# A change to a kernel

A Trainium2 kernel in raw Bass. Each change is traced through the code before it is run; then its result is given, and at the end why.

## The inputs

From the reference program:

~~~python
D_MODEL = 1024
BATCH = 1
SEQ = 1024
DEPTH = 2
CHUNK = 64
Q_BLOCK = 128
RMS_EPS = 1e-6
N_BUCKETS = 32
MAX_DISTANCE = 128
A_HEADS = 4
A_HEAD_DIM = 64
A_V_DIM = 2 * A_HEAD_DIM
A_WIDTH = A_HEADS * A_V_DIM
B_HEADS = 8
B_HEAD_DIM = 64
B_WIDTH = B_HEADS * B_HEAD_DIM
IDX_HEADS = 8
IDX_DIM = 64
TOPK_MAX = 256
BIAS_HEADS = A_HEADS + B_HEADS
L0_WIDTH = A_WIDTH + B_WIDTH
L0_SIZES = (A_HEADS * 2 * A_HEAD_DIM, A_HEADS * 2 * A_HEAD_DIM, A_WIDTH,
            B_WIDTH, B_HEAD_DIM, B_HEAD_DIM,
            IDX_HEADS * IDX_DIM, IDX_DIM, IDX_HEADS,
            L0_WIDTH)
L0_COLS = sum(L0_SIZES)
C_HEADS = 16
C_NOPE = 64
C_ROPE = 32
C_V = 64
Q_LORA = 384
KV_LORA = 256
C_WIDTH = C_HEADS * C_V
ROPE_THETA = 10000.0
L1_SIZES = (Q_LORA, KV_LORA, C_ROPE, C_WIDTH)
L1_COLS = sum(L1_SIZES)
N_EVEN = (DEPTH + 1) // 2
N_ODD = DEPTH // 2
DEPTH_2 = 1
HEAD_DIM = 64
MIX_WIDTH = D_MODEL
ATTN_WIDTH = MIX_WIDTH // 2
FOURIER_WIDTH = MIX_WIDTH - ATTN_WIDTH
Q_PER_KV = 4
def setup_inputs(seed=0):
    out = dict(first_inputs(seed))
    for name, value in second_inputs(seed + 1).items():
        if name != "x":
            out[name + "_2"] = value
    return out
def setup_inputs(seed=0):
    import zlib
    import numpy as np
    out = dict(_drawn_inputs(seed))
    spreads = {}
    factors = {'e_norm': 3.543,
     'e_lam_k1': 5.14,
     'e_lam_q2': 5.408,
     'e_subln': 7.591,
     'o_norm': 8.0,
     'o_q_norm': 8.0,
     'o_kv_norm': 8.0,
     'final_norm': 2.769,
     'rel_bias_2': 4.604,
     'b_ada_2': 3.554,
     'norm_mix_g_2': 8.0,
     'norm_ffn_g_2': 8.0,
     'b_fourier_2': 8.0,
     'q_norm_g_2': 8.0,
     'k_norm_g_2': 8.0,
     'sink_2': 8.0}
    for name, (base, spread) in spreads.items():
        noise = np.random.default_rng([zlib.crc32(name.encode()), seed]).standard_normal(out[name].shape)
        drawn = base * np.exp(spread * noise) if base else spread * noise
        out[name] = __import__('jax').numpy.asarray(drawn.astype(out[name].dtype))
    for name, factor in factors.items():
        out[name] = (out[name] * factor).astype(out[name].dtype)
    return out
~~~

## The kernel

This version passes the check below. Parts that the changes do not touch are left out, as marked.

~~~python
import math
from contextlib import ExitStack
import numpy as np
import concourse.bass as bass
from concourse import mybir
F32 = mybir.dt.float32
F32R = mybir.dt.float32r
I32 = mybir.dt.int32
U32 = mybir.dt.uint32
ALU = mybir.AluOpType
ACT = mybir.ActivationFunctionType
AX = mybir.AxisListType
P = 128
SEQ = 1024
D = 1024
NB = SEQ // P
KD = D // P
# ... lines 18 to 31 left out
class Core:
    def __init__(self, nc, ctx):
        self.nc, self.ctx = nc, ctx
        self.scope = ctx
        self.taken = []
    def sb(self, name, shape, dtype=F32):
        return self.scope.enter_context(self.nc.sbuf_tensor(name, shape, dtype))
    def sem(self, name):
        self.taken.append(self.nc.alloc_semaphore(name=name))
# ... lines 41 to 49 left out
class Chain:
    def __init__(self, core, name):
        self.sem, self.n, self.eng = core.sem(name), 0, None
# ... lines 53 to 58 left out
def rows(ap):
    return ap.rearrange("(k p) n -> p k n", p=P)
def tables_stage(k, a, t):
    nc = k.nc
    with ExitStack() as scope:
# ... lines 64 to 79 left out
        block = scope.enter_context(nc.Block())
# ... lines 81 to 103 left out
        def _(e):
# ... lines 105 to 113 left out
            for i in range(2):
                nc.vector.tensor_tensor_reduce(out=lamp[:, i, :], in0=lamv[:, 2 * i, :], in1=lamv[:, 2 * i + 1, :],
                                               scale=1.0, scalar=0.0, op0=ALU.mult, op1=ALU.add,
# ... lines 117 to 120 left out
def norm_stage(k, tag, t, src, gain, hT, ndim=D, keep=None, mod=None, copy_d=None):
    nc = k.nc
    kc = ndim // P
    with ExitStack() as scope:
        k.scope = scope
        from_dram = keep is None
# ... lines 127 to 136 left out
        per = min(4, kc)
        parts = [(c, min(per, kc - c)) for c in range(0, kc, per)]
        NG = len(parts)
        block = scope.enter_context(nc.Block())
        @block.sync
        def _(sp):
# ... lines 143 to 146 left out
            if copy_d is not None:
# ... lines 148 to 163 left out
        def _(e):
# ... lines 165 to 170 left out
            if mod is not None:
                link(nc.vector.scalar_tensor_tensor(gcol[:], mod[0], 1.0, gcol[:], ALU.add, ALU.mult))
            def move(b):
                for i, (c, n) in enumerate(parts):
# ... lines 175 to 177 left out
                    last = nc.vector.tensor_tensor(
                        dst, t.ps[:, g % 4, 0:n * P].rearrange("p (c n) -> p c n", n=P),
                        gcol[:, c:c + n].unsqueeze(2).broadcast_to([P, n, P]), ALU.mult)
                    if mod is not None:
                        link(last)
                        last = nc.vector.tensor_tensor(dst, dst, mod[1][:, c:c + n].unsqueeze(2).broadcast_to([P, n, P]), ALU.add)
# ... lines 184 to 201 left out
class Strip:
    def __init__(self, kind, n, loads, put):
        self.kind, self.n, self.loads, self.put = kind, n, loads, put
        self.groups = n // P * 2 if kind == "T" else NB
class Projection:
    def __init__(self, k, tag, t, hT, kc, strips, wbuf, banks):
        self.k, self.t, self.hT, self.kc, self.strips, self.w, self.banks = k, t, hT, kc, strips, wbuf, banks
        self.w_in = k.sems(f"{tag}_win", 2)
        self.made = k.sem(f"{tag}_made")
        self.put = k.sem(f"{tag}_put")
        self.first = [sum(s.groups for s in strips[:i]) for i in range(len(strips) + 1)]
        self.loaded = []
        seen = [0, 0]
        for i, s in enumerate(strips):
            seen[i % 2] += 16 * len(s.loads)
            self.loaded.append(seen[i % 2])
    def sp(self, e):
        for i, s in enumerate(self.strips):
            if i >= 2:
                e.wait_ge(self.made, self.first[i - 1])
            for c, ap in s.loads:
                e.dma_start(self.w[i % 2][:, :, c:c + ap.shape[1]], rows(ap)).then_inc(self.w_in[i % 2], 16)
    def pe(self, e):
        nc, hT = self.k.nc, self.hT
        for i, s in enumerate(self.strips):
            e.wait_ge(self.w_in[i % 2], self.loaded[i])
            w = self.w[i % 2]
            for j in range(s.groups):
                g = self.first[i] + j
# ... lines 231 to 243 left out
    def act(self, e):
        for i, s in enumerate(self.strips):
            for j in range(s.groups):
                g = self.first[i] + j
                e.wait_ge(self.made, g + 1)
                s.put(e, j, self.t.ps[:, self.banks[g % len(self.banks)], 0:512 if s.kind == "T" else s.n]).then_inc(self.put, 1)
def put_T(nc, dst, c0=0):
    def put(e, j, ps):
        return nc.scalar.activation(dst[:, c0 + j // 2, (j % 2) * 512:(j % 2 + 1) * 512], ps, ACT.Copy)
    return put
def put_K(nc, dst, c0=0, c1=None):
    def put(e, j, ps):
        return nc.scalar.activation(dst[:, j, c0:c1], ps, ACT.Copy)
    return put
def put_padded(nc, dst):
    def put(e, j, ps):
        s = slice((j % 2) * 512, (j % 2 + 1) * 512)
        nc.scalar.activation(dst[0:64, 0, s], ps[0:64, :], ACT.Copy)
        return nc.scalar.activation(dst[64:128, 1, s], ps[64:128, :], ACT.Copy)
    return put
class GateSpill:
    def __init__(self, k, tag, gate_d):
        self.nc = k.nc
        self.tile = [k.sb(f"{tag}_g{i}", [P, 512]) for i in range(2)]
        self.ready = k.sem(f"{tag}_gready")
        self.stored = k.sems(f"{tag}_gst", 2)
        self.gate_d = gate_d
# ... lines 271 to 276 left out
            e.wait_ge(self.ready, n + 1)
            return self.nc.scalar.nop()
        return put
    def pool(self, e):
        for n in range(2 * NB):
            strip, j = n // NB, n % NB
            e.wait_ge(self.ready, n + 1)
            e.dma_start(self.gate_d[j * P:(j + 1) * P, strip * 512:(strip + 1) * 512],
                        self.tile[n % 2][:]).then_inc(self.stored[n % 2], 16)
        for i in range(2):
            e.wait_ge(self.stored[i], 16 * NB)
class Map:
    def __init__(self, lhsT, rhs, width, adds, sink=None, stage=None):
        self.lhsT, self.rhs, self.width, self.adds, self.sink, self.stage = lhsT, rhs, width, adds, sink, stage
class Unit:
    def __init__(self, block, maps, values, out, last, after=None):
        self.block, self.maps, self.values, self.out, self.last, self.after = block, maps, values, out, last, after
# ... lines 294 to 300 stand in the diff
        for u, unit in enumerate(units):
            self.vfirst.append(n)
            n += len(unit.maps)
            two += len(unit.maps) == 2
            self.joins.append(two)
            self.unit_of += [u] * len(unit.maps)
        self.width = max(u.maps[0].width for u in units)
        sb, sem = k.sb, k.sem
        self.p = [sb(f"{tag}_p{i}", [P, self.width]) for i in range(4)]
        self.pT = [sb(f"{tag}_pT{i}", [P, 4 * P]) for i in range(2)]
        self.mixT = sb(f"{tag}_mixT", [P, turns, P])
        self.stat = sb(f"{tag}_stat", [P, 6, 8])
        self.y = [sb(f"{tag}_y{i}", [P, D]) for i in range(2)]
        self.qk = sem(f"{tag}_scores")
        self.mx = sem(f"{tag}_max")
        self.pr = sem(f"{tag}_probs")
        self.ready = sem(f"{tag}_joined")
        self.tr = sem(f"{tag}_turned")
        self.trm = sem(f"{tag}_turned_moved")
        self.av = sem(f"{tag}_summed")
        self.ov = sem(f"{tag}_out_moved")
        self.mixed = sem(f"{tag}_mixed")
        self.ft = sem(f"{tag}_end_made")
        self.fm = sem(f"{tag}_end_moved")
        self.yr = sem(f"{tag}_y_done")
# ... lines 326 to 332 stand in the diff
            g += len(u.groups)
        self.gfirst.append(g)
        self.nturn = (turns + 3) // 4
        self.nend = self.nturn + 2
    def S(self, v):
        return self.t.ps[:, 2 * (v % 2):2 * (v % 2) + 2, :].rearrange("p b n -> p (b n)")
    def pe_scores(self, e, u, only=None):
        nc = self.k.nc
        for i, m in enumerate(self.units[u].maps):
            if only is not None and i != only:
                continue
            v = self.vfirst[u] + i
            if self.q_ready:
                self.q_ready(e, u, v)
            if v >= 2:
                e.wait_ge(self.pr, v - 1)
            S = self.S(v)
# ... lines 350 to 353 left out
    def pe_turn(self, e, u):
        nc, unit, v = self.k.nc, self.units[u], self.vfirst[u]
# ... lines 356 to 359 left out
        for i, (c, n) in enumerate(unit.groups):
            g = self.gfirst[u] + i
            if g >= 2:
                e.wait_ge(self.trm, g - 1)
            for j in range(n):
                last = nc.tensor.transpose(self.t.ps[:, 4 + g % 2, j * P:(j + 1) * P],
                                           self.p[v % 4][:, (c + j) * P:(c + j + 1) * P], self.t.ident[:])
            last.then_inc(self.tr, 1)
    def pe_sum(self, e, u):
        nc, unit = self.k.nc, self.units[u]
        if u:
            e.wait_ge(self.ov, u)
        O = self.t.ps[:, 6, 0:unit.out.shape[1]]
        for i, (c, n) in enumerate(unit.groups):
            g = self.gfirst[u] + i
            e.wait_ge(self.trm, g + 1)
            for j in range(n):
# ... lines 377 to 423 stand in the diff
                    e.wait_ge(self.tr, g + 1)
                    if g >= 2:
                        e.wait_ge(self.av, g - 1)
                    nc.scalar.activation(self.pT[g % 2][:, 0:n * P], t.ps[:, 4 + g % 2, 0:n * P],
                                         ACT.Copy).then_inc(self.trm, 1)
            if nxt is not None:
                for i, m in enumerate(self.units[nxt].maps):
                    v = self.vfirst[nxt] + i
                    s = slice(v % 8, v % 8 + 1)
                    e.wait_ge(self.mx, v + 1)
                    if v >= 4:
                        e.wait_ge(self.tr, self.gfirst[self.unit_of[v - 4] + 1])
                    if m.sink is not None:
                        nc.scalar.activation(self.stat[:, 4, s], m.sink, ACT.Exp, bias=self.stat[:, 1, s])
# ... lines 438 to 456 stand in the diff
        def scores(u, only):
            for i, m in enumerate(self.units[u].maps):
                if i != only:
                    continue
                v = self.vfirst[u] + i
                s = slice(v % 8, v % 8 + 1)
                e.wait_ge(self.qk, v + 1)
                S, top, far = self.S(v), st[:, 0, s], None
                def add_max(c, tile):
                    part = S[:, c:c + tile.shape[1]]
                    return nc.vector.tensor_tensor_reduce(out=part, in0=part, in1=tile, scale=1.0, scalar=-3.0e38,
                                                          op0=ALU.add, op1=ALU.max, accum_out=top)
                if m.adds[0][1] is None:
                    c = m.adds[0][0]
                    link(nc.vector.memset(S[0:CHUNK, c:c + CHUNK], NEG))
                    link(nc.vector.reduce_max(top, S[:, 0:m.width], AX.X))
                elif len(m.adds) == 2:
# ... lines 474 to 476 left out
                else:
                    if m.adds[0][0]:
                        far = st[:, 4, s]
                        link.note(nc.vector.reduce_max(far, S[:, 0:m.adds[0][0]], AX.X))
                    link(add_max(*m.adds[0]))
                if far is not None:
                    nc.vector.tensor_scalar(st[:, 1, s], top, far, -self.scale, ALU.max, ALU.mult).then_inc(self.mx, 1)
                elif m.sink is not None:
                    link(nc.vector.tensor_scalar(top, top, self.scale, m.sink, ALU.mult, ALU.max))
                    nc.vector.tensor_scalar(st[:, 1, s], top, -1.0, None, ALU.mult).then_inc(self.mx, 1)
                else:
                    nc.vector.tensor_scalar(st[:, 1, s], top, -self.scale, None, ALU.mult).then_inc(self.mx, 1)
        def join(u):
            v, two = self.vfirst[u], len(self.units[u].maps) == 2
            s = slice(v % 8, v % 8 + 1)
            e.wait_ge(self.pr, v + len(self.units[u].maps))
            if two:
# ... lines 494 to 496 left out
                w = self.units[u].maps[0].width
# ... lines 498 to 500 left out
            elif self.units[u].maps[0].sink is not None:
                link(nc.vector.tensor_tensor(st[:, 2, s], st[:, 2, s], st[:, 4, s], ALU.add))
            link(nc.vector.reciprocal(st[:, 5, u % 8:u % 8 + 1], st[:, 2, s]))
        def out(u):
            e.wait_ge(self.av, self.gfirst[u + 1])
            dv = self.units[u].out.shape[1]
            nc.vector.tensor_scalar(self.units[u].out, self.t.ps[:, 6, 0:dv],
                                    st[:, 5, u % 8:u % 8 + 1], None, ALU.mult).then_inc(self.ov, 1)
            if self.units[u].after:
                e.wait_ge(self.ov, u + 1)
                self.units[u].after(e)
            if self.units[u].last and self.mix_end:
                e.wait_ge(self.ov, u + 1)
                self.mix_end(e, self.units[u].block)
        for far, nxt, cur, _ in self.steps():
            two = nxt is not None and len(self.units[nxt].maps) == 2
            if two:
                join(nxt)
            if far is not None:
                scores(far, 0)
            if nxt is not None and not two:
                join(nxt)
            if cur is not None:
                b = self.units[cur].block
                if b >= 2 and self.units[cur - 1].last:
                    e.wait_ge(self.fm, (b - 1) * self.nend)
                out(cur)
            if far is not None and len(self.units[far].maps) == 2:
                scores(far, 1)
    def pool(self, e, b):
        e.wait_ge(self.fm, (b + 1) * self.nend)
        self.add_end(e, b, self.y[b % 2]).then_inc(self.yr, 1)
        e.wait_ge(self.yr, b + 1)
    def store(self, e, b, dst):
        e.wait_ge(self.yr, b + 1)
        e.dma_start(dst[b * P:(b + 1) * P, :], self.y[b % 2][:]).then_inc(self.yst[b % 2], 16)
    def stored(self, e):
        for i in range(2):
            e.wait_ge(self.yst[i], 16 * (NB // 2))
def offset_bias(tensor_ap, heads, first, n):
    return bass.AP(tensor_ap.tensor, heads[0] * P * REL_LEN + REL_ZERO - first,
# ... lines 542 to 549 left out
def layer0(k, a, t):
    nc = k.nc
    with ExitStack() as persist:
# ... lines 553 to 560 left out
        with ExitStack() as proj:
            k.scope = proj
            hT = k.sb("l0_hT", [P, KD, SEQ])
            norm_stage(k, "n0", t, a["x"][0], a["e_norm"][0], hT)
            layer0_project(k, a, t, proj, hT, qaT, kaT, va, qbT, kbz, vw, sel)
        layer0_attend(k, a, t, qaT, kaT, va, qbT, kbz, vw, sel)
def layer0_project(k, a, t, scope, hT, qaT, kaT, va, qbT, kbz, vw, sel):
    nc = k.nc
    k.scope = scope
    w = [k.sb(f"l0_w{i}", [P, KD, 512]) for i in range(2)]
# ... lines 571 to 575 left out
    early = Projection(k, "l0e", t, hT, KD, [
# ... lines 577 to 581 left out
        block = s.enter_context(nc.Block())
# ... lines 583 to 599 left out
    late = Projection(k, "l0l", t, hT, KD, [
# ... lines 601 to 612 left out
        block = s.enter_context(nc.Block())
# ... lines 614 to 664 left out
def layer0_attend(k, a, t, qaT, kaT, va, qbT, kbz, vw, sel):
    nc = k.nc
    with ExitStack() as scope:
        k.scope = scope
        bias = k.sb("l0_bias", [P, 12, 2 * P])
        wo = k.sb("l0_wo", [P, KD, D])
# ... lines 671 to 677 left out
        w_in, b_in, biased = k.sem("l0_wo_in"), k.sem("l0_bias_in"), k.sem("l0_bias_ready")
# ... lines 679 to 684 left out
        units = []
        for b in range(NB):
# ... lines 687 to 689 left out
            for h in range(A_HEADS):
                maps = [Map(qz[h % 2][m][:], kaT[:, h, 0:w], w, [near(h, b)]) for m in range(2)]
                units.append(Unit(b, maps, lambda c, h=h: va[:, c, h * A_V:(h + 1) * A_V],
                                  mix[:, h * A_V:(h + 1) * A_V], False,
                                  lambda e, b=b, h=h: after_a(e, b, h)))
            for h in range(B_HEADS):
                adds = [near(A_HEADS + h, b)]
                if b in SEL_AT:
                    adds.append((0, sel[:, SEL_AT[b]:SEL_AT[b] + w]))
                c0 = A_HEADS * A_V + h * B_DIM
                units.append(Unit(b, [Map(qbT[:, h // 2, q], kbz[:, h % 2, 0:w], w, adds)],
# ... lines 701 to 703 left out
        def q_ready(e, u, v):
# ... lines 705 to 708 left out
        def squares(e, b, h):
            part = t.mix[b % 2][:, h * A_V:(h + 1) * A_V]
            at.link(nc.vector.tensor_tensor_reduce(out=sq[:], in0=part, in1=part, scale=1.0, scalar=0.0,
                                                   op0=ALU.mult, op1=ALU.add, accum_out=ms[:, 0, h:h + 1]))
        def norm_a(e, b):
# ... lines 714 to 722 left out
            if b == 0:
                e.wait_ge(w_in, 32)
                link(V.tensor_scalar(subln[:], subln[:], 1.0 - LAM_INIT, None, ALU.mult))
            for h in range(A_HEADS):
                part = t.mix[b % 2][:, h * A_V:(h + 1) * A_V]
                last = V.scalar_tensor_tensor(part, part, y[:, h:h + 1], subln[:], ALU.mult, ALU.mult)
            last.then_inc(normed, 1)
        def after_a(e, b, h):
            squares(e, b, h)
            if h == A_HEADS - 1:
                norm_a(e, b)
        def gate_mix(e, b):
            e.wait_ge(g_in, 16 * (b + 1))
            e.wait_ge(normed, b + 1)
            e.wait_ge(at.ov, len(units) // NB * (b + 1))
            mix = t.mix[b % 2]
            nc.gpsimd.tensor_tensor(mix[:], mix[:], G[:], ALU.mult).then_inc(at.mixed, 1)
            e.wait_ge(at.mixed, b + 1)
        def add_end(e, b, y):
# ... lines 742 to 748 stand in the diff
            e.dma_start(bias[:, :, :], offset_bias(t.rel1_d, range(12), P, 2 * P)).then_inc(b_in, 16)
            e.dma_start(subln[:], a["e_subln"].broadcast_to([P, A_V])).then_inc(w_in, 16)
            e.dma_start(wo[:], rows(a["e_w_o"][0])).then_inc(w_in, 16)
            for b in range(NB):
                if b:
                    e.wait_ge(at.mixed, b)
                e.dma_start(G[:], t.gate_d[b * P:(b + 1) * P, :]).then_inc(g_in, 16)
                if b >= 2:
                    e.wait_ge(at.yr, b - 1)
                e.dma_start(xb[b % 2][:], a["x"][0][b * P:(b + 1) * P, :]).then_inc(x_in[b % 2], 16)
                if b:
                    at.store(e, b - 1, t.x1_d)
            at.store(e, NB - 1, t.x1_d)
            at.stored(e)
        @block.tensor
        def _(e):
            at.pe(e)
# ... lines 766 to 773 left out
            at.dve(e)
        @block.gpsimd
        def _(e):
            for i in range(2):
                for m in range(2):
                    nc.gpsimd.memset(qz[i][m][64 * (1 - m):64 * (1 - m) + 64, :], 0.0).then_inc(zeroed, 1)
            e.wait_ge(zeroed, 4)
            def stage(b, h):
                for m in range(2):
                    n = 2 * (A_HEADS * b + h) + m
                    if n >= 4:
                        e.wait_ge(at.qk, staged_map(n - 4) + 1)
                    nc.gpsimd.tensor_copy(qz[h % 2][m][64 * m:64 * m + 64, :],
                                          qaT[64 * m:64 * m + 64, h, b * P:(b + 1) * P]).then_inc(staged, 1)
                e.wait_ge(staged, n + 1)
            for b in range(NB):
                for h in range(A_HEADS):
# ... lines 791 to 797 stand in the diff
    nc = k.nc
    with ExitStack() as persist:
        k.scope = persist
        kT = k.sb("l1_kT", [C_DIM, C_HEADS, SEQ])
        v = k.sb("l1_v", [P, NB, C_HEADS * C_V])
        with ExitStack() as latents:
            k.scope = latents
            lat = k.sb("l1_lat", [P, NB, Q_LORA + KV_LORA + C_ROPE])
            with ExitStack() as proj:
                k.scope = proj
                hT = k.sb("l1_hT", [P, KD, SEQ])
                norm_stage(k, "n1", t, t.x1_d, a["o_norm"][0], hT)
                layer1_project(k, a, t, proj, hT, lat)
            k.scope = latents
            qlT = k.sb("l1_qlT", [P, Q_LORA // P, SEQ])
            klT = k.sb("l1_klT", [P, KV_LORA // P, SEQ])
            norm_stage(k, "nq", t, None, a["o_q_norm"][0], qlT, Q_LORA, lat[:, :, 0:Q_LORA])
# ... lines 815 to 817 left out
def layer1_project(k, a, t, scope, hT, lat):
    nc = k.nc
    k.scope = scope
    w = [k.sb(f"l1_w{i}", [P, KD, 512]) for i in range(2)]
# ... lines 822 to 824 left out
    pr = Projection(k, "l1", t, hT, KD, [
# ... lines 826 to 831 left out
        block = s.enter_context(nc.Block())
# ... lines 833 to 844 left out
def layer1_heads(k, a, t, lat, qlT, klT, kT, v):
    nc, ps = k.nc, t.ps
    HALF = C_ROPE // 2
    KQ, KK = Q_LORA // P, KV_LORA // P
    with ExitStack() as scope:
# ... lines 850 to 865 left out
        block = scope.enter_context(nc.Block())
        @block.sync
        def _(e):
# ... lines 869 to 874 left out
            e.dma_start(wq[:], rows(a["o_w_uq"][0])).then_inc(wq_in, 16)
# ... lines 876 to 881 left out
        def _(e):
# ... lines 883 to 904 left out
            def project(b):
                for i in range(NQ):
                    group(lambda c: qlT[:, c, b * P:(b + 1) * P], lambda c: wq[:, c, i * 512:(i + 1) * 512], KQ, 512)
            project(0)
            for b in range(NB):
                if b + 1 < NB:
                    project(b + 1)
# ... lines 912 to 923 left out
        def _(e):
            g = 0
            for i in range(NK):
                h, half = i // 2 * 2, slice(i % 2 * 512, i % 2 * 512 + 512)
                e.wait_ge(made, g + 1)
                nc.scalar.activation(kT[0:C_NOPE, h, half], ps[0:64, g % 4, :], ACT.Copy)
                nc.scalar.activation(kT[0:C_NOPE, h + 1, half], ps[64:128, g % 4, :], ACT.Copy).then_inc(moved, 1)
                g += 1
            for i in range(NV):
                e.wait_ge(made, g + 1)
                nc.scalar.activation(v[:, i // 2, i % 2 * 512:i % 2 * 512 + 512], ps[:, g % 4, :], ACT.Copy).then_inc(moved, 1)
                g += 1
            def project(b):
# ... lines 937 to 939 left out
                for i in range(NQ):
                    e.wait_ge(made, g + 1)
                    nc.scalar.activation(qtok[b % 2][:].rearrange("p h n -> p (h n)")[:, i * 512:(i + 1) * 512],
                                         ps[:, g % 4, :], ACT.Copy).then_inc(moved, 1)
                    g += 1
            project(0)
            for b in range(NB):
                if b + 1 < NB:
                    project(b + 1)
                if b >= 2:
                    e.wait_ge(stored[b % 2], 16 * (b // 2))
                for i in range(4):
                    e.wait_ge(qturn, 4 * b + i + 1)
                    nc.scalar.activation(qT[b % 2][:, 4 * i:4 * i + 4, :].rearrange("p h n -> p (h n)"),
                                         ps[0:C_DIM, 4 + i, :], ACT.Copy).then_inc(qmoved, 1)
# ... lines 955 to 979 left out
class Modulation:
    PARTS = 16
    def __init__(self, k, a, t):
        self.nc, self.t, self.W = k.nc, t, a["w_ada_2"][0]
        self.n = 6 * D // self.PARTS
        self.steps = self.PARTS * KD // 2
        self.w = [k.sb(f"ada_w{i}", [P, 2, self.n]) for i in range(2)]
        self.acc = k.sb("ada_acc", [P, self.n])
        self.c = k.sb("ada_c", [P, KD])
        self.c_dram = a["c_2"][0]
        self.c_in, self.silu, self.w_in = k.sem("ada_c_in"), k.sem("ada_silu"), k.sems("ada_in", 2)
        self.done, self.out, self.ops = k.sem("ada_done"), k.sem("ada_out"), 0
# ... lines 992 to 994 left out
    def load(self, e, i):
        part, c = i // 4, i % 4 * 2
        e.dma_start(self.w[i % 2][:], rows(self.W[c * P:(c + 2) * P, part * self.n:(part + 1) * self.n])).then_inc(self.w_in[i % 2], 16)
# ... lines 998 to 1002 left out
    def step(self, e, i):
        pool, part = self.nc.gpsimd, i // 4
        def op(ins):
            self.ops += 1
            ins.then_inc(self.done, 1)
            e.wait_ge(self.done, self.ops)
        e.wait_ge(self.w_in[i % 2], 16 * (i // 2 + 1))
        for j in range(2):
            c = i % 4 * 2 + j
            dst = self.w[i % 2][:, j, :] if c else self.acc[:]
            if c == 0 and part:
                e.wait_ge(self.out, 16 * part)
            op(pool.tensor_tensor(dst, self.w[i % 2][:, j, :], self.c[:, c:c + 1].broadcast_to([P, self.n]), ALU.mult))
            if c:
                op(pool.tensor_tensor(self.acc[:], self.acc[:], dst, ALU.add))
        if i + 2 < self.steps:
            self.load(e, i + 2)
        if i % 4 == 3:
            e.dma_start(self.t.ada_d[:, part * self.n:(part + 1) * self.n], self.acc[:]).then_inc(self.out, 16)
def layer1_attend(k, a, t, kT, v):
    nc = k.nc
    with ExitStack() as scope:
        k.scope = scope
        wo = k.sb("l1_wo", [P, KD, D])
# ... lines 1027 to 1030 left out
        w_in, g_in = k.sem("l1_wo_in"), k.sem("l1_g_in")
        ada = Modulation(k, a, t)
        x_in, q_in = k.sems("l1_x_in", 2), k.sems("l1_q_in", 2)
        units = []
        for b in range(NB):
            w = (b + 1) * P
            for h in range(C_HEADS):
                units.append(Unit(b, [Map(qT[b % 2][:, h, :], kT[:, h, 0:w], w, [(w - CHUNK, None)])],
                                  lambda c, h=h: v[:, c, h * C_V:(h + 1) * C_V],
                                  t.mix[b % 2][:, h * C_V:(h + 1) * C_V], h == C_HEADS - 1))
        def q_ready(e, u, v):
            if u % C_HEADS == 0:
                b = u // C_HEADS
                e.wait_ge(q_in[b % 2], 16 * (b // 2 + 1))
        def mix_end(e, b):
            e.wait_ge(g_in, 16 * (b + 1))
            nc.vector.tensor_tensor(t.mix[b % 2][:], t.mix[b % 2][:], G[:], ALU.mult).then_inc(at.mixed, 1)
        def add_end(e, b, y):
            if b == 0:
                e.wait_ge(w_in, 16)
# ... lines 1051 to 1072 stand in the diff
            at.stored(e)
        @block.tensor
        def _(e):
            e.wait_ge(w_in, 16)
            at.pe(e)
        @block.scalar
        def _(e):
            ada.act(e)
            at.act(e)
        @block.vector
        def _(e):
            at.dve(e)
# ... lines 1085 to 1096 stand in the diff
    nc, ps = k.nc, t.ps
    NM = 6 * KD
    with ExitStack() as scope:
        k.scope = scope
        part = k.sb("mod_part", [P, NM * P])
        ones = k.sb("mod_ones", [P, 1])
        b_row = k.sb("mod_b", [NM, P])
        m_row = k.sb("mod_rows", [NM, P])
        b_col = k.sb("mod_bcol", [P, NM])
        p_in, b_in, one, made, turned, added, out = (k.sem(f"mod_{n}") for n in ("in", "b_in", "one", "made", "turned", "added", "out"))
        block = scope.enter_context(nc.Block())
        @block.sync
        def _(e):
            e.dma_start(part[:], t.ada_d).then_inc(p_in, 16)
            e.dma_start(b_row[:], a["b_ada_2"][0].rearrange("(j p) -> j p", p=P)).then_inc(b_in, 16)
            e.wait_ge(added, 3)
            e.dma_start(t.mod_d.rearrange("(j p) -> j p", p=P), m_row[:]).then_inc(out, 16)
            e.wait_ge(out, 16)
# ... lines 1115 to 1145 left out
        block = scope.enter_context(nc.Block())
# ... lines 1147 to 1175 left out
def mixing(k, a, t):
    with ExitStack() as persist:
# ... lines 1178 to 1182 left out
        with ExitStack() as scope:
# ... lines 1184 to 1187 left out
            with ExitStack() as inner:
                k.scope = inner
                hT = k.sb("m_hT", [P, KD, SEQ])
                with ExitStack() as xs:
# ... lines 1192 to 1194 left out
                    norm_stage(k, "nm", t, None, a["norm_mix_g_2"][0], hT, D, X, (t.mod[:, KD:2 * KD], t.mod[:, 0:KD]))
                k.scope = inner
                w = [k.sb(f"m_w{i}", [P, KD, 512]) for i in range(2)]
                W = a["w_in_2"][0]
                def put_kv(e, j, ps):
                    k.nc.scalar.activation(ktok[:, j, :], ps[:, 0:P], ACT.Copy)
                    return k.nc.scalar.activation(v[:, j, :], ps[:, P:2 * P], ACT.Copy)
                pr = Projection(k, "m", t, hT, KD, [
# ... lines 1203 to 1218 left out
def fourier_stage(k, a, t, ufT, yfT, qtok, ktok, qT, kz):
    nc, ps = k.nc, t.ps
    PAIRS = 4
    with ExitStack() as scope:
# ... lines 1223 to 1238 left out
        block = scope.enter_context(nc.Block())
        @block.sync
        def _(e):
# ... lines 1242 to 1247 left out
            for i, n in enumerate(("c_seq_cos", "c_seq_sin")):
                e.dma_start(seq[i][:], rows(a[n])).then_inc(seq_in[i], 16)
# ... lines 1250 to 1292 left out
        def _(e):
            for g in range(2 * NB):
                e.wait_ge(amade, g + 1)
                b, h = g // 2, g % 2
                nc.scalar.activation(ab[:, b, 2 * h:2 * h + 2, :, :].rearrange("p a b c -> p (a b c)"),
                                     ps[:, g % 4, :], ACT.Copy).then_inc(amoved, 1)
# ... lines 1299 to 1304 left out
            for b in range(NB):
                e.wait_ge(turned, b + 1)
                s = slice(b * P, (b + 1) * P)
                nc.scalar.activation(qT[:, :, s], ps[:, 4, :].rearrange("p (c n) -> p c n", n=P), ACT.Copy, scale=gq[:])
                for i in range(W_KV):
                    for par in range(2):
                        r = slice(64 * par, 64 * par + 64)
                        last = nc.scalar.activation(kz[r, i, par, s], ps[64 * i:64 * i + 64, 5, 0:P], ACT.Copy, scale=gk[r, :])
# ... lines 1313 to 1335 left out
def window_attend(k, a, t, yfT, qT, kz, v):
    nc = k.nc
    with ExitStack() as scope:
        k.scope = scope
        bias = k.sb("w_bias", [P, W_HEADS, 3 * P])
        wo = k.sb("w_wo", [P, KD, D])
# ... lines 1342 to 1345 left out
        w_in, b_in = k.sem("w_wo_in"), k.sem("w_bias_in")
        x_in = k.sems("w_x_in", 2)
        scaled = k.sem("w_scaled")
        units = []
        for b in range(NB):
            k0, k1 = max(b - 1, 0), min(b + 2, NB)
            off = (k0 - b + 1) * P
            w = (k1 - k0) * P
            for h in range(W_HEADS):
                kv = h // (W_HEADS // W_KV)
                units.append(Unit(b, [Map(qT[:, h // 2, b * P:(b + 1) * P], kz[:, kv, h % 2, k0 * P:k1 * P], w,
                                          [(0, bias[:, h, off:off + w])], sink=sink[:, h:h + 1])],
                                  lambda c, k0=k0, kv=kv: v[:, k0 + c, kv * W_DIM:(kv + 1) * W_DIM],
                                  t.mix[b % 2][:, h * W_DIM:(h + 1) * W_DIM], h == W_HEADS - 1))
        def mix_end(e, b):
            nc.vector.nop().then_inc(at.mixed, 1)
        def add_end(e, b, y):
            nc.gpsimd.tensor_tensor(y[:], y[:], g1[:], ALU.mult).then_inc(scaled, 1)
            e.wait_ge(scaled, b + 1)
            e.wait_ge(x_in[b % 2], 16 * (b // 2 + 1))
# ... lines 1366 to 1372 stand in the diff
            e.dma_start(bias[:, :, :], offset_bias(t.rel2_d, range(8), P, 3 * P)).then_inc(b_in, 16)
            e.dma_start(sink[:], a["sink_2"].broadcast_to([P, W_HEADS])).then_inc(b_in, 16)
            e.dma_start(wo[:], rows(a["w_out_2"][0])).then_inc(w_in, 16)
            e.dma_start(g1[:], t.mod_d[2 * D:3 * D].unsqueeze(0).broadcast_to([P, D])).then_inc(w_in, 16)
            for b in range(NB):
                if b >= 2:
                    e.wait_ge(at.yr, b - 1)
                e.dma_start(xb[b % 2][:], t.x3_d[b * P:(b + 1) * P, :]).then_inc(x_in[b % 2], 16)
                if b:
                    at.store(e, b - 1, t.out)
            at.store(e, NB - 1, t.out)
            at.stored(e)
        @block.tensor
        def _(e):
            e.wait_ge(w_in, 32)
            at.pe(e)
        @block.scalar
# ... lines 1390 to 1397 left out
        def _(e):
            e.wait_ge(w_in, 32)
            for b in range(NB):
                at.pool(e, b)
def experts(k, a, t):
    nc = k.nc
    with ExitStack() as persist:
# ... lines 1405 to 1407 left out
        with ExitStack() as scope:
            k.scope = scope
            hT = k.sb("e_hT", [P, KD, SEQ])
            norm_stage(k, "ne", t, t.out, a["norm_ffn_g_2"][0], hT, D, None,
                       (t.mod[:, 4 * KD:5 * KD], t.mod[:, 3 * KD:4 * KD]), t.xn_d)
            router_stage(k, a, t, hT, gate_w, token)
        expert_stage(k, a, t, gate_w, token)
def router_stage(k, a, t, hT, gate_w, token):
    nc, ps = k.nc, t.ps
    E = EXPERTS
    with ExitStack() as scope:
        k.scope = scope
        wr = k.sb("r_w", [P, KD, E])
# ... lines 1421 to 1426 left out
        w_in, made, sub, ex, soft, turned, moved, chosen, back = (
            k.sem(f"r_{n}") for n in ("w_in", "made", "sub", "exp", "soft", "turned", "moved", "chosen", "back"))
        link = Chain(k, "r_chain")
        block = scope.enter_context(nc.Block())
        per = lambda i: s[:, i, :].unsqueeze(2).broadcast_to([P, NB, E])
        @block.sync
        def _(e):
            e.dma_start(wr[:], rows(a["w_router_2"][0])).then_inc(w_in, 16)
        @block.tensor
        def _(e):
            e.wait_ge(w_in, 16)
            for b in range(NB):
                for c in range(KD):
                    last = nc.tensor.matmul(ps[:, 0, b * E:(b + 1) * E], hT[:, c, b * P:(b + 1) * P], wr[:, c, :],
                                            start=c == 0, stop=c == KD - 1)
# ... lines 1442 to 1454 left out
        def _(e):
# ... lines 1456 to 1461 left out
            nc.vector.tensor_tensor(a_, logits, per(0), ALU.subtract).then_inc(sub, 1)
# ... lines 1463 to 1465 left out
            nc.vector.tensor_tensor(a_, a_, per(2), ALU.mult).then_inc(soft, 1)
# ... lines 1467 to 1477 left out
def expert_stage(k, a, t, gate_w, token):
    nc, ps = k.nc, t.ps
    HK = KD // 2
    SLOTS = 3
    with ExitStack() as scope:
# ... lines 1483 to 1486 left out
        xf = k.sb("x_f", [P, KD, P])
        xT = [k.sb(f"x_T{part}", [P, KD, P], F32R) for part in "hl"]
        h = k.sb("x_h", [P, FF])
        hT = [k.sb(f"x_hT{part}", [P, KD, P], F32R) for part in "hl"]
        yo = k.sb("x_y", [P, D])
        g2 = k.sb("x_g2", [P, D])
        gain = k.sb("x_gain", [P, KD])
        w_in = k.sems("x_w_in", SLOTS)
# ... lines 1495 to 1502 left out
        block = scope.enter_context(nc.Block())
# ... lines 1504 to 1507 left out
        def _(e):
            e.dma_start(g2[:], t.mod_d[5 * D:6 * D].unsqueeze(0).broadcast_to([P, D])).then_inc(small, 16)
            e.dma_start(gain[:], a["norm_ffn_g_2"][0].rearrange("(c p) -> p c", p=P), allow_slow_non_contiguous=True).then_inc(small, 16)
            def load(x, i):
# ... lines 1512 to 1514 left out
                e.dma_start(raw[i % SLOTS][:], rows(src)).then_inc(w_in[i % SLOTS], 16)
# ... lines 1516 to 1539 left out
        def _(e):
            def turn_x(x):
# ... lines 1542 to 1544 left out
                for c in range(KD):
# ... lines 1546 to 1563 left out
            for x in range(EXPERTS):
# ... lines 1565 to 1572 left out
                for c in range(KD):
# ... lines 1574 to 1580 left out
        def _(e):
            def high(n):
                if n >= N:
                    return
                e.wait_ge(w_in[n % SLOTS], 16 * (n // SLOTS + 1))
                if n >= SLOTS:
                    e.wait_ge(w_used, n - SLOTS + 1)
                nc.scalar.activation(flat(w[n % SLOTS][0][:]), flat(raw[n % SLOTS][:]), ACT.Copy).then_inc(w_high, 1)
            def x_high(x):
# ... lines 1590 to 1592 left out
                nc.scalar.activation(flat(xT[0][:]), flat(xf[:]), ACT.Copy).then_inc(xhigh, 1)
# ... lines 1594 to 1596 left out
            for x in range(EXPERTS):
# ... lines 1598 to 1604 left out
                for i in range(2):
                    e.wait_ge(hturn, 2 * x + i + 1)
                    nc.scalar.activation(flat(hT[0][:, 4 * i:4 * i + 4, :]), ps[:, 2 + i, :], ACT.Copy).then_inc(hhigh, 1)
# ... lines 1608 to 1613 left out
        def _(e):
# ... lines 1615 to 1621 left out
            def move_x(x):
                if x:
                    e.wait_ge(xready, x)
                for i in range(2):
# ... lines 1626 to 1629 left out
                    nc.vector.tensor_tensor(dst, dst, col(t.mod[:, 3 * KD:4 * KD]), ALU.add).then_inc(xmoved, 1)
# ... lines 1631 to 1634 left out
            link(nc.vector.scalar_tensor_tensor(gain[:], t.mod[:, 4 * KD:5 * KD], 1.0, gain[:], ALU.add, ALU.mult))
# ... lines 1636 to 1665 left out
def shared(k):
    t = Shared()
    t.ps = k.ctx.enter_context(k.nc.psum_tensor("ps", [P, 8, 512], F32))
# ... lines 1669 to 1679 left out
    t.mod = k.sb("mod", [P, 6 * KD])
    t.qT_d = k.dram("qT_d", [NB, C_DIM, C_HEADS * P])
    return t
def constants():
# ... lines 1684 to 1686 left out
    far = 8 + (np.log(np.maximum(n, 1).astype(np.float32) / np.float32(8)) / np.float32(math.log(16))
               * np.float32(8)).astype(np.int32)
    bucket = np.where(rel > 0, 16, 0) + np.where(n < 8, n, np.minimum(far, 15))
# ... lines 1690 to 1694 left out
    turn = 2 * np.pi * (np.arange(64)[:, None] * np.arange(64)[None, :] % 64) / 64
    norm = 1 / math.sqrt(64 * SEQ)
    chan = np.stack([np.cos(turn), np.sin(turn)], axis=1) * norm
    c["c_chan"] = np.concatenate([chan, chan], axis=2).astype(np.float32)
    turn = 2 * np.pi * (np.arange(SEQ)[:, None] * np.arange(SEQ)[None, :] % SEQ) / SEQ
    c["c_seq_cos"], c["c_seq_sin"] = np.cos(turn).astype(np.float32), -np.sin(turn).astype(np.float32)
# ... lines 1701 to 1715 left out
_INS = ["x", "rel_bias", "e_norm", "e_w_in", "e_lam_q1", "e_lam_k1", "e_lam_q2", "e_lam_k2", "e_subln", "e_w_o",
        "o_norm", "o_w_in", "o_q_norm", "o_w_uq", "o_kv_norm", "o_w_ukv", "o_w_o", "final_norm", "c_2",
# ... lines 1718 to 1731 left out
~~~

## The check

Each version is built for the chip and then run in the instruction-level simulator with its race detector on. The run must end, and the outputs must be finite and agree with the reference within bounds. A version can fail by a data race, a semaphore race, a deadlock, NaN or inf, wrong values, a read of memory that it has not written, or a refusal by the build. The simulator fills memory that was never written with NaN and refuses most reads of bytes that still belong to an earlier tile. The race detector takes semaphore waits and drains, with what follows from them, as order. Queue order serves between TensorE's matmuls and transposes, except in the row-tile case below; on another engine it does not order a compute instruction's write after an earlier compute instruction's read, whatever the distance. It also counts as data races, when nothing orders them, two engines on one PSUM bank and 32-partition quadrant, reads included; two matmuls from different row tiles of one tiling mode into one bank and quadrant; and two Pool instructions in which different Q7 cores both read or both write the same 16 partitions, the cores being counted from each operand's start partition. A wait on an engine's compute instruction covers its earlier compute instructions. Most reads of SBUF or PSUM bytes last written under another tensor's name are refused, padding included.

## Change 1, to the kernel above

~~~diff
--- before.py
+++ after.py
@@ -294,7 +294,7 @@
         self.nk = maps[0].width // P
         self.groups = [(c, min(4, self.nk - c)) for c in range(0, self.nk, 4)]
 class Attention:
-    def __init__(self, k, tag, t, units, scale, turns, lhs_out, w_out, mix_end, root_end, add_end, q_ready=None):
+    def __init__(self, k, tag, t, units, scale, turns, lhs_out, w_out, mix_end, add_end, q_ready=None):
         self.k, self.t, self.units, self.scale = k, t, units, scale
         self.vfirst, self.joins, n, two = [], [], 0, 0
         self.unit_of = []
@@ -326,7 +326,7 @@
         self.yst = k.sems(f"{tag}_ystored", 2)
         self.link = Chain(k, f"{tag}_dve_chain")
         self.turns, self.lhs_out, self.w_out = turns, lhs_out, w_out
-        self.mix_end, self.root_end, self.add_end, self.q_ready = mix_end, root_end, add_end, q_ready
+        self.mix_end, self.add_end, self.q_ready = mix_end, add_end, q_ready
         self.gfirst, g = [], 0
         for u in units:
             self.gfirst.append(g)
@@ -377,47 +377,78 @@
                 last = nc.tensor.matmul(O, self.pT[g % 2][:, j * P:(j + 1) * P], unit.values(c + j),
                                         start=c + j == 0, stop=c + j == unit.nk - 1)
             last.then_inc(self.av, 1)
-    def pe_end(self, e, b):
+    def plan_end(self):
+        per = len(self.units) // NB
+        plan = [[] for _ in range(per)]
+        for i in range(self.nturn):
+            plan[1 + i].append(("turn", i))
+        first = 1 + self.nturn
+        m = min((per - first) // 2, 6)
+        for h in range(2):
+            for i in range(m):
+                plan[first + h * m + i].append(("project", h, range(KD * i // m, KD * (i + 1) // m)))
+        return plan
+    def pe_piece(self, e, b, piece):
         nc, t = self.k.nc, self.t
         n0 = b * self.nend
-        e.wait_ge(self.mixed, b + 1)
-        for i in range(self.nturn):
+        if piece[0] == "turn":
+            i = piece[1]
+            if i == 0:
+                e.wait_ge(self.mixed, b + 1)
             if n0 + i:
                 e.wait_ge(self.fm, n0 + i)
             for j in range(4 * i, min(4 * i + 4, self.turns)):
                 last = nc.tensor.transpose(t.ps[:, 7, (j % 4) * P:(j % 4 + 1) * P],
                                            t.mix[b % 2][:, j * P:(j + 1) * P], t.ident[:])
             last.then_inc(self.ft, 1)
-        for h in range(2):
-            e.wait_ge(self.fm, n0 + self.nturn + h)
-            for c in range(KD):
+        else:
+            h, chunks = piece[1:]
+            if 0 in chunks:
+                e.wait_ge(self.fm, n0 + self.nturn + h)
+            for c in chunks:
                 last = nc.tensor.matmul(t.ps[:, 7, :], self.lhs_out(b, c), self.w_out[:, c, h * 512:(h + 1) * 512],
                                         start=c == 0, stop=c == KD - 1)
-            last.then_inc(self.ft, 1)
+            if KD - 1 in chunks:
+                last.then_inc(self.ft, 1)
+    def act_piece(self, e, b, piece):
+        nc, t = self.k.nc, self.t
+        n0 = b * self.nend
+        if piece[0] == "turn":
+            i = piece[1]
+            n = min(4, self.turns - 4 * i)
+            e.wait_ge(self.ft, n0 + i + 1)
+            nc.scalar.activation(self.mixT[:, 4 * i:4 * i + n, :].rearrange("p c n -> p (c n)"),
+                                 t.ps[:, 7, 0:n * P], ACT.Copy).then_inc(self.fm, 1)
+        elif KD - 1 in piece[2]:
+            h = piece[1]
+            e.wait_ge(self.ft, n0 + self.nturn + h + 1)
+            if b >= 2 and h == 0:
+                e.wait_ge(self.yst[b % 2], 16 * (b // 2))
+            nc.scalar.activation(self.y[b % 2][:, h * 512:(h + 1) * 512], t.ps[:, 7, :],
+                                 ACT.Copy).then_inc(self.fm, 1)
     def steps(self):
-        U = len(self.units)
+        U, plan = len(self.units), self.plan_end()
         some = lambda u: u if 0 <= u < U else None
         for s in range(-2, U):
-            end = self.units[s].block - 1 if s > 0 and self.units[s - 1].last else None
-            yield some(s + 2), some(s + 1), some(s), end
-        yield None, None, None, self.units[-1].block
+            b, at = s // len(plan), s % len(plan)
+            yield some(s + 2), some(s + 1), some(s), [(b - 1, p) for p in plan[at]] if b > 0 else []
+        for pieces in plan:
+            yield None, None, None, [(NB - 1, p) for p in pieces]
     def pe(self, e):
-        for far, _, cur, end in self.steps():
+        for far, _, cur, pieces in self.steps():
             if cur is not None:
                 self.pe_turn(e, cur)
             if far is not None:
                 self.pe_scores(e, far, 0)
+            for b, piece in pieces:
+                self.pe_piece(e, b, piece)
             if cur is not None:
                 self.pe_sum(e, cur)
             if far is not None and len(self.units[far].maps) == 2:
                 self.pe_scores(e, far, 1)
-            if end is not None:
-                self.pe_end(e, end)
     def act(self, e):
         nc, t = self.k.nc, self.t
-        for _, nxt, cur, end in self.steps():
-            if end is not None and self.root_end:
-                self.root_end(e, end)
+        for _, nxt, cur, pieces in self.steps():
             if cur is not None:
                 for i, (c, n) in enumerate(self.units[cur].groups):
                     g = self.gfirst[cur] + i
@@ -438,19 +469,8 @@
                     nc.scalar.activation(self.p[v % 4][:, 0:m.width], self.S(v)[:, 0:m.width], ACT.Exp,
                                          bias=self.stat[:, 1, s], scale=self.scale,
                                          accum_out=self.stat[:, 2, s]).then_inc(self.pr, 1)
-            if end is not None:
-                n0 = end * self.nend
-                for i in range(self.nturn):
-                    n = min(4, self.turns - 4 * i)
-                    e.wait_ge(self.ft, n0 + i + 1)
-                    nc.scalar.activation(self.mixT[:, 4 * i:4 * i + n, :].rearrange("p c n -> p (c n)"),
-                                         t.ps[:, 7, 0:n * P], ACT.Copy).then_inc(self.fm, 1)
-                for h in range(2):
-                    e.wait_ge(self.ft, n0 + self.nturn + h + 1)
-                    if end >= 2 and h == 0:
-                        e.wait_ge(self.yst[end % 2], 16 * (end // 2))
-                    nc.scalar.activation(self.y[end % 2][:, h * 512:(h + 1) * 512], t.ps[:, 7, :],
-                                         ACT.Copy).then_inc(self.fm, 1)
+            for b, piece in pieces:
+                self.act_piece(e, b, piece)
     def dve(self, e):
         nc, link, st = self.k.nc, self.link, self.stat
         link.eng = e
@@ -742,7 +762,7 @@
             e.wait_ge(x_in[b % 2], 16 * (b // 2 + 1))
             return nc.gpsimd.tensor_tensor(y[:], y[:], xb[b % 2][:], ALU.add)
         at = Attention(k, "a0", t, units, A_DIM ** -0.5, KD, lambda b, c: at.mixT[:, c, :], wo,
-                       None, None, add_end, q_ready)
+                       None, add_end, q_ready)
         block = scope.enter_context(nc.Block())
         @block.sync
         def _(e):
@@ -791,7 +811,8 @@
                     stage(b, h)
                     if b and h == 2:
                         gate_mix(e, b - 1)
-                        at.pool(e, b - 1)
+                if b:
+                    at.pool(e, b - 1)
             gate_mix(e, NB - 1)
             at.pool(e, NB - 1)
 def layer1(k, a, t):
@@ -1051,22 +1072,25 @@
             e.wait_ge(x_in[b % 2], 16 * (b // 2 + 1))
             return nc.gpsimd.tensor_tensor(y[:], y[:], xb[b % 2][:], ALU.add)
         at = Attention(k, "a1", t, units, C_DIM ** -0.5, KD, lambda b, c: at.mixT[:, c, :], wo,
-                       mix_end, None, add_end, q_ready)
+                       mix_end, add_end, q_ready)
         block = scope.enter_context(nc.Block())
         @block.sync
         def _(e):
-            for b in range(NB):
+            def load_q(b):
                 if b >= 2:
                     e.wait_ge(at.qk, C_HEADS * (b - 1))
                 e.dma_start(qT[b % 2][:].rearrange("p h n -> p (h n)"), t.qT_d[b]).then_inc(q_in[b % 2], 16)
-                if b == 0:
-                    e.dma_start(wo[:], rows(a["o_w_o"][0])).then_inc(w_in, 16)
+            load_q(0)
+            e.dma_start(wo[:], rows(a["o_w_o"][0])).then_inc(w_in, 16)
+            for b in range(NB):
                 if b:
                     e.wait_ge(at.mixed, b)
                 e.dma_start(G[:], t.gate_d[b * P:(b + 1) * P, :]).then_inc(g_in, 16)
                 if b >= 2:
                     e.wait_ge(at.yr, b - 1)
                 e.dma_start(xb[b % 2][:], t.x1_d[b * P:(b + 1) * P, :]).then_inc(x_in[b % 2], 16)
+                if b + 1 < NB:
+                    load_q(b + 1)
                 if b:
                     at.store(e, b - 1, t.x2_d)
             at.store(e, NB - 1, t.x2_d)
@@ -1085,12 +1109,12 @@
         @block.gpsimd
         def _(e):
             ada.start(e)
-            per = ada.steps // NB
-            for b in range(NB):
-                for i in range(per):
-                    ada.step(e, per * b + i)
-                    if b and i == per // 2:
-                        at.pool(e, b - 1)
+            first = [ada.steps * sum(b + 5 for b in range(n)) // sum(b + 5 for b in range(NB)) for n in range(NB + 1)]
+            for b in range(NB):
+                for i in range(first[b], first[b + 1]):
+                    ada.step(e, i)
+                if b:
+                    at.pool(e, b - 1)
             e.wait_ge(ada.out, 16 * ada.PARTS)
             at.pool(e, NB - 1)
 def modulation_stage(k, a, t):
@@ -1366,7 +1390,7 @@
             return nc.gpsimd.tensor_tensor(y[:], y[:], xb[b % 2][:], ALU.add)
         at = Attention(k, "a2", t, units, W_DIM ** -0.5, 4,
                        lambda b, c: yfT[:, c, b * P:(b + 1) * P] if c < 4 else at.mixT[:, c - 4, :], wo,
-                       mix_end, None, add_end)
+                       mix_end, add_end)
         block = scope.enter_context(nc.Block())
         @block.sync
         def _(e):
~~~

### Trace

1. Hunks in order.
- `Attention.__init__`: the `root_end` parameter and attribute go.
- `pe_end` becomes `plan_end`, `pe_piece` and `act_piece`. They touch PSUM bank 7, `mixT`, `y`, and semaphores `mixed`, `fm`, `ft`, `yst`.
- `steps`: the fourth item is now a list of pieces of block b-1, spread over the steps of block b.
- `pe`: pieces run after `pe_scores(e, far, 0)` and before `pe_sum`. `act`: pieces run at the end of a step, and the `root_end` call goes.
- Layer 0: constructor argument dropped; in the Pool queue, `at.pool(e, b - 1)` moves from after `gate_mix` at h == 2 to after all four `stage` calls.
- Layer 1: constructor argument dropped; `load_q` runs one block ahead; Pool's modulation steps are divided unevenly, and `at.pool` follows them.
- Window layer: constructor argument dropped.

2. Constructor: all three calls lose exactly one positional `None` before `add_end`. Layer 0 passes `None, add_end, q_ready`, layer 1 `mix_end, add_end, q_ready`, and the window `mix_end, add_end`. The positions match the new signature.

3. Plan sizes.
- Layer 0 has 4 + 8 = 12 units a block and `turns` = 8, so `nturn` = 2 and `nend` = 4. Turns stand at 1 and 2, `first` = 3, m = min(9 // 2, 6) = 4. Half 0 is at 3..6 and half 1 at 7..10, two chunks each.
- Layer 1 has 16 units: m = 6, halves at 3..8 and 9..14. Chunk ranges are 0-1, 1-2, 2-4, 4-5, 5-6, 6-8, covering all 8.
- Window has 8 units, `nturn` = 1, m = 3, halves at 2..4 and 5..7, ranges 0-2, 2-5, 5-8.
Every half has one piece with chunk 0 and one with chunk 7, so `ft` still rises `nend` times a block.

4. Can bank 7 be overwritten before ACT reads it, now that the group is open across steps? Each turn waits `fm >= n0 + i`, and each half waits `fm >= n0 + nturn + h` at its chunk 0. ACT reads only after `ft`. Scores use banks 0-3, turned probabilities 4-5 and sums 6, so nothing else enters bank 7 and its accumulation bits are not disturbed by another group. `mixT` is rewritten for block b only after `ft` of b's turn, and by then PE has issued and, through the earlier `fm` waits, finished block b-1's projections. This suspicion closes.

5. Does PE's turn wait resolve in layer 0? Block 0's turn 0 runs at step 13, waiting `mixed >= 1`. Pool reaches `gate_mix(e, 0)` after `stage(1, 2)`, and needs `at.ov >= 12`, which DVE gives for unit 11 at step 11. `stage(1, 2)` waits on `qk` for the scores of unit 12, which PE issues at step 10. `stage(1, 3)`, needed for far unit 15 at step 13, follows `gate_mix`, whose needs are all met before that step. No cycle here.

6. Now the moved `at.pool` in layer 0. Pool's order for b = 1 is `stage(1,0)`, `stage(1,1)`, `stage(1,2)`, `gate_mix(0)`, `stage(1,3)`, `at.pool(0)`, and then for b = 2 `stage(2,0)`. `at.pool(0)` begins with `e.wait_ge(self.fm, (b + 1) * self.nend)`, that is `fm >= 4`. Until that passes, `stage(2,0)` does not start on the same queue.

7. Where does `fm` reach 4? Block 0's pieces are yielded with b = s // 12 = 1. Turns at steps 13 and 14 bring `fm` to 2; half 0 ends at step 18 and brings 3. Half 1's last piece, chunks 6 and 7, is at plan index 10, step 22. Only `if KD - 1 in chunks: last.then_inc(self.ft, 1)` raises `ft` to 4, and ACT's `fm` increment to 4 waits on `ft >= 4`.

8. What precedes that piece on PE? At step 22, `far` = 24, which is block 2, head 0, an A unit. PE runs `pe_turn(22)`, then `pe_scores(e, 24, 0)`, and only then `pe_piece`. The scores' operand is `qz[0][0][:]`, whose block 2 contents come from `stage(2, 0)` with n = 16. `pe_scores` calls `self.q_ready(e, u, v)` before its matmul.

9. Does `q_ready` wait on that staging? Its body is left out. What is printed: `staged` is incremented by each Pool copy into `qz`, `q_ready` is passed to layer 0's `Attention`, and the matmul reads Pool-written bytes with no other visible wait. Only a wait on `staged` can order it, and the version before, which is race-free, requires that order. Without such a wait, the scores would race Pool's copy. So PE at step 22 waits for `stage(2, 0)`.

10. The cycle: PE's scores of unit 24 wait for `staged` 17; Pool's `stage(2, 0)` stands behind `at.pool(0)`; that waits for `fm` 4; ACT's `fm` 4 waits for `ft` 4; PE increments it only after the scores of unit 24. No DVE or sync action raises any of these counts. Could an earlier block's `fm` surplus help? The count at that moment is exactly 3, since block 0 is the first. It holds on every schedule, being program order on in-order queues with semaphore waits; the Trainium skill says of TensorE that MATMULs start and complete in program order.

11. Was the earlier order free of this? There `pe_end` for block 0 ran whole at step 12 and `at.pool(0)` sat before `stage(1, 3)`, needed only at step 13. So the change itself brings the cycle.

12. Layer 1, briefly: `load_q(b + 1)` waits `qk >= 16 * b` and stands after `yr >= b - 1`, which is `at.pool(b - 2)`. That needs block b-2's half 1 at step 16(b-1) + 14, and unit 16(b+1) is scored at step 16b + 14, a block later. No cycle. Pool's modulation steps do not gate PE's scores.

13. The window layer: `fm` for block b-1 ends at step 8b + 7, and `at.pool` there gates only stores and `xb` loads. DVE's wait `fm >= (b - 1) * nend` for a reused `mix` concerns block b-2, finished one block earlier. Nothing circular.

14. Weighing: one fault, in layer 0, met at step 22 of the first attention stage, certain given that PE's read of `qz` is gated on staging. Layers after it are never reached. The forecast is that the kernel deadlocks.

Verdict before the run: it deadlocks (chance of passing: 4 in 100).

### Result

The version deadlocked.

~~~text
DeadlockException: Deadlock detected!
simulate(): machine quiescent with 11 timeline(s) still parked — deadlock:
  Core 0: PE waits for PL, PL waits for ACT, ACT waits for PE.
  The program has branches, so an instruction said to be still to come may never run.
  Core 0: PE is stuck at I-2710 (EventSemaphore, just before kernel.py:352): l0_staged (Sem147) is 16 and must be >= 17. PL I-6971 (TensorCopy, kernel.py:806) would add 1, but comes 3 instructions after I-6967, where PL is stuck; 47 more instructions would add to it.
  Core 0: PL is stuck at I-6967 (EventSemaphore, just before kernel.py:763): a0_end_moved (Sem160) is 3 and must be >= 4. ACT I-4574 (Activation, kernel.py:427) would add 1, but ACT is stuck at it; 28 more instructions would add to it.
  Core 0: ACT is stuck at I-4574 (Activation, kernel.py:427): a0_end_made (Sem159) is 3 and must be >= 4. PE I-2713 (Matmult, kernel.py:409) would add 1, but comes 3 instructions after I-2710, where PE is stuck; 28 more instructions would add to it.
  Core 0: DVE is stuc
~~~

## Trying a fix

Step 10 found it. In the message `l0_staged` 16 of 17 is PE's wait, `a0_end_moved` 3 of 4 Pool's, `a0_end_made` 3 of 4 ACT's. `at.pool` for a block must follow `stage(b, 0)` of the block two later; moving it keeps the plan of pieces whole.

~~~diff
--- before.py
+++ after.py
@@ -812,6 +812,7 @@
                     if b and h == 2:
                         gate_mix(e, b - 1)
-                if b:
-                    at.pool(e, b - 1)
+                    if b >= 2 and h == 0:
+                        at.pool(e, b - 2)
+            at.pool(e, NB - 2)
             gate_mix(e, NB - 1)
             at.pool(e, NB - 1)
~~~

`stage(2, 0)` now raises `staged` to 18 before Pool waits for `fm` 4, and `stage(2, 1)` is first needed at step 23, after the last piece of block 0. `gate_mix(b - 1)` needs `G` loaded after `store(b - 3)`, whose `at.pool` is already past. All eight blocks are still finished once each. The remaining risk is a fault in the later layers, which the deadlock hid. Chance of passing: 86 in 100.

The patched version passed the check.

The run confirms that the wait cycle is gone and that the deadlock hid no further fault which the check finds; the patched version was not run on a chip. This cures the fault. It gives up the change's place for `at.pool`, which now follows `stage(b, 0)`. The cause's "must follow" holds only while the last piece stays at plan index 10 or later; at index 9 or earlier, by the code, the place that the change gave `at.pool` works.

## Why change 1 failed

A queue that stages operands for look-ahead scores must not, ahead of that staging, wait for work which PE issues after those scores. The rule comes from the code and the message.

A chip would hang too (not run): the Trainium skill on debugging hangs names an unsatisfiable set of semaphore waits as a cause.

The trace in hindsight. The forecast was right, and by the real cause. Steps 6 to 10 decided it.

Step 9 inferred `q_ready`'s wait from left-out lines; the message confirms it.

Step 12 is false in "Pool's modulation steps do not gate PE's scores". They do indirectly: `at.pool` follows `ada.step` in Pool's queue and raises `yr`, which sync awaits before `load_q(b + 1)`, whose `q_in` `q_ready` awaits. No cycle follows, since the printed modulation waits concern only its own operations, loads and stores.

Step 13 is too narrow in "gates only stores and `xb` loads": through a store, `at.pool` also leads to `yst`, which ACT awaits before it refills that `y` two blocks later. This closes no cycle either, and the patched version passes.

To carry over. When end-of-block work is spread over the next block's steps and a helper queue waits for its last piece, check that this piece is issued before the first look-ahead scores whose operand that queue stages afterwards.
